# A change to a kernel

A Trainium2 kernel in Tile. Each change is traced through the code before it is run; then its result is given, and at the end why.

## The inputs

From the reference program:

~~~python
D_MODEL = 1024
BATCH = 1
SEQ = 512
DEPTH = 1
GRID_W = 64
CTX_LEN = 256
N_MIXERS = 4
D_FF = 4 * D_MODEL
N_MOD = 6
EPS = 1e-6
CONV_W = 3
HG_HEAD_DIM = 128
HG_HEADS = D_MODEL // HG_HEAD_DIM
HG_CHUNK = 32
S5_GROUP = 16
S5_GROUPS = D_MODEL // S5_GROUP
S5_STATE = 64
S5_DT_MIN = 1e-3
S5_DT_MAX = 1e-1
NA_HEADS = 16
NA_HEAD_DIM = D_MODEL // NA_HEADS
NA_ROWS = 8
NA_COLS = 16
NA_STRIP = 2 * NA_COLS
DEPTH_2 = 2
N_ATTN_HEADS = 8
HEAD_DIM = D_MODEL // 16
ATTN_DIM = N_ATTN_HEADS * HEAD_DIM
Q_BLOCK = 128
FORGET_BIAS_MEAN = 3.0
POOL_WINDOWS = (2, 4, 8, 16)
N_POOL_GROUPS = len(POOL_WINDOWS)
POOL_GROUP_DIM = D_MODEL // 8
POOL_DIM = N_POOL_GROUPS * POOL_GROUP_DIM
EVEN_IN_DIM = 3 * ATTN_DIM + N_ATTN_HEADS + POOL_DIM
EVEN_MIX_DIM = ATTN_DIM + POOL_DIM
CONV_DIM = D_MODEL
CONV_WIDTH = 31
D_FF_2 = 2816
FFN_CONV_WIDTH = 3
N_EVEN = (DEPTH_2 + 1) // 2
N_ODD = DEPTH_2 // 2
_drawn_inputs = setup_inputs
def setup_inputs(seed=0):
    out = dict(first_inputs(seed))
    for name, value in second_inputs(seed + 1).items():
        if name != "x":
            out[name + "_2"] = value
    return out
def setup_inputs(seed=0):
    import zlib
    import numpy as np
    out = dict(_drawn_inputs(seed))
    spreads = {}
    factors = {'norm_gains': 3.136,
     'even_q_norm_g_2': 6.268,
     'even_k_norm_g_2': 4.957,
     'odd_dw_b_2': 3.386,
     'odd_ln_b_2': 6.951,
     'ffn_conv_b_2': 3.341,
     'odd_norm_g_2': 3.405,
     'odd_ln_g_2': 3.218}
    for name, (base, spread) in spreads.items():
        noise = np.random.default_rng([zlib.crc32(name.encode()), seed]).standard_normal(out[name].shape)
        drawn = base * np.exp(spread * noise) if base else spread * noise
        out[name] = jnp.asarray(drawn.astype(out[name].dtype))
    for name, factor in factors.items():
        out[name] = (out[name] * factor).astype(out[name].dtype)
    return out
~~~

## The kernel

This version passes the check below. Parts that the changes do not touch are left out, as marked.

~~~python
import math
from contextlib import ExitStack
import concourse.bass as bass
import concourse.tile as tile
from concourse import mybir
from concourse._compat import with_exitstack
F32 = mybir.dt.float32
F32R = mybir.dt.float32r
I32 = mybir.dt.int32
AF = mybir.ActivationFunctionType
ALU = mybir.AluOpType
AX = mybir.AxisListType
P = 128
D = 1024
T = 512
KB = D // P
NT = T // P
EPS = 1e-6
NH = 8
DH = 64
DA = DH + 2
POOL_W = (2, 4, 8, 16)
FF = 2816
FB = FF // P
CW = 31
PAD = CW - 1
NLEAD = 7
N_STAGE = 3
N_SPLIT = 6
MASKED = -3.0e38
_COLS = [
# ... lines 32 to 37 left out
_OFF = {}
# ... lines 39 to 42 left out
NPAR = _n
SC_ORDER = [(KB * g + i) for i in range(KB) for g in (1, 2, 0)]
THIRDS = ((0, 11), (11, 22), (22, 32))
HALVES = ((0, 11), (11, 22))
def ksplit(k0, k1):
    n = -(-(k1 - k0) // 8)
    step = -(-(k1 - k0) // n)
    return [(k, min(k + step, k1)) for k in range(k0, k1, step)]
class Stream:
    def __init__(self, nc, pool, chunks, n_stage, n_split):
        self.nc, self.pool, self.chunks = nc, pool, chunks
        self.n_stage, self.n_split = n_stage, n_split
        self.staged, self.parts = {}, {}
        self.n_dma = self.n_cut = self.used = 0
        self.late = []
    def load(self, n):
        while self.n_dma < min(n, len(self.chunks)):
            ap = self.chunks[self.n_dma]
            w = ap.shape[-1]
            t = self.pool.tile([P, 1024], F32, tag="stage", name="stage", bufs=self.n_stage)
            self.nc.sync.dma_start(out=t[:, :w], in_=ap)
            self.staged[self.n_dma] = (t, w)
            self.n_dma += 1
    def cut(self, n, late=False):
        nc = self.nc
        while self.n_cut < min(n, len(self.chunks)):
            self.load(self.n_cut + 1)
            t, w = self.staged.pop(self.n_cut)
            hi = self.pool.tile([P, 1024], F32R, tag="whi", name="whi", bufs=self.n_split)
            lo = self.pool.tile([P, 1024], F32R, tag="wlo", name="wlo", bufs=self.n_split)
# ... lines 73 to 76 left out
        if not late:
            self.finish()
    def finish(self):
        for lo, t, hi in self.late:
            self.nc.vector.tensor_sub(lo, t, hi)
        self.late = []
        self.load(self.n_cut + self.n_stage)
    def take(self):
        self.cut(self.used + 1)
        p = self.parts.pop(self.used)
        self.used += 1
        return p
    def ahead(self, lag=1, late=False):
        self.cut(self.used + self.n_split - lag, late)
@with_exitstack
def fused(ctx: ExitStack, tc: tile.TileContext, a, out: bass.AP):
    nc = tc.nc
    V, S, PE, G = nc.vector, nc.scalar, nc.tensor, nc.gpsimd
    ctx.enter_context(tc.manual_schedule())
    const = ctx.enter_context(tc.tile_pool(name="const", bufs=1))
    xp = ctx.enter_context(tc.tile_pool(name="xp", bufs=1))
    yp = ctx.enter_context(tc.tile_pool(name="yp", bufs=8))
    xa = ctx.enter_context(tc.tile_pool(name="xa", bufs=16))
    wsp = ctx.enter_context(tc.tile_pool(name="wsp", bufs=1))
    wk = ctx.enter_context(tc.tile_pool(name="wk", bufs=7))
    small = ctx.enter_context(tc.tile_pool(name="small", bufs=2))
    psum = ctx.enter_context(tc.tile_pool(name="psum", bufs=8, space=bass.MemoryType.PSUM))
    def bank(name="ps"):
        return psum.tile([P, T], F32, tag="ps", name=name)
    def work(name="wk"):
        return wk.tile([P, T], F32, tag="wk", name=name)
# ... lines 108 to 114 left out
    def plan_mlp(w_in, w_out, parts, per, extra):
        n_in, total = 0, parts[-1][1]
        for k0, k1 in parts:
            upto = min(k1 + extra, total)
            for n in range(n_in * per, upto * per):
                chunks.append(w_in[n])
            n_in = max(n_in, upto)
            for n in range(KB):
                for p0, p1 in ksplit(k0, k1):
                    chunks.append(w_out[n][:, p0 * P:p1 * P])
# ... lines 125 to 142 left out
    W = Stream(nc, wsp, chunks, N_STAGE, N_SPLIT)
    cs = const.tile([P, KB], F32, name="cs")
    nc.sync.dma_start(out=cs, in_=a["c"])
    st = ExitStack()
    adap = st.enter_context(tc.tile_pool(name="adap", bufs=2))
    st1 = ExitStack()
    adap1 = st1.enter_context(tc.tile_pool(name="adap1", bufs=2))
    ada1 = {}
    N_ADA1 = 4
    def load_ada1(b):
        if b < KB:
            t = adap1.tile([P, 2, KB, P], F32, tag="ada1", name="ada1", bufs=N_ADA1)
            nc.sync.dma_start(out=t.rearrange("p m k c -> p (m k c)"), in_=a["ada1"][b])
            ada1[b] = t
    x = []
    for b in range(KB):
        t = xp.tile([P, T], F32, name=f"x{b}")
        nc.sync.dma_start(out=t, in_=a["x"][b])
        x.append(t)
    par = const.tile([P, NPAR], F32, name="par")
    for b in range(N_ADA1):
# ... lines 164 to 166 left out
        W.load(min(b + 1, N_STAGE))
    def col(name, j=0, n=1):
        o = _OFF[name] + j
        return par[:, o:o + n]
    ones = const.tile([P, P], F32, name="ones")
    V.memset(ones, 1.0)
    ident = const.tile([P, P], F32, name="ident")
    G.affine_select(out=ident, in_=ones, pattern=[[1, P]], base=0, channel_multiplier=-1,
                    compare_op=ALU.is_equal, fill=0.0)
    upper = const.tile([P, P], F32, name="upper")
    G.affine_select(out=upper, in_=ones, pattern=[[1, P]], base=0, channel_multiplier=-1,
                    compare_op=ALU.is_ge, fill=0.0)
    mask_f = const.tile([P, P], F32, name="mask_f")
    V.memset(mask_f, 0.0)
    G.affine_select(out=mask_f, in_=mask_f, pattern=[[-1, P]], base=0, channel_multiplier=1,
                    compare_op=ALU.is_ge, fill=MASKED)
    identr = const.tile([P, P], F32R, name="identr")
    V.tensor_copy(identr, ident)
    def rsqrt(src, n, scale, name, late=None, eps=True):
        v = src
        if eps:
            v = small.tile([P, 64], F32, tag="rv", name="rv")[:, :n]
            V.tensor_scalar(v, src, scale, EPS, op0=ALU.mult, op1=ALU.add)
        y = small.tile([P, 64], F32, tag=f"ry{name}", name="ry")[:, :n]
        V.tensor_scalar(y.bitcast(I32), v.bitcast(I32), 1, None, op0=ALU.logical_shift_right)
        hv = small.tile([P, 64], F32, tag="rh", name="rh")[:, :n]
        V.tensor_scalar(hv, v, -9.0 / 128.0, None, op0=ALU.mult)
        V.tensor_scalar(y.bitcast(I32), y.bitcast(I32), -1.0, float(0x5F3759DF), op0=ALU.mult, op1=ALU.add)
        t = small.tile([P, 64], F32, tag="rt", name="rt")[:, :n]
# ... lines 196 to 198 left out
        V.scalar_tensor_tensor(y, t, 5.0, y, op0=ALU.add, op1=ALU.mult)
        V.tensor_mul(t, y, y)
        V.tensor_scalar(y, y, 0.375, None, op0=ALU.mult)
# ... lines 202 to 204 left out
        V.scalar_tensor_tensor(y, t, 1.5, y, op0=ALU.add, op1=ALU.mult)
        return y
    class Sums:
        def __init__(self, slot):
            self.slot, self.acc, self.last = slot, None, None
        def _next(self):
            if self.acc is None:
                self.acc = wk.tile([P, T], F32, tag=f"acc{self.slot}", name="acc", bufs=1)
                return self.acc, False
            return work("term"), True
        def _add(self, t, last):
            if last:
                self.last = t
            else:
                V.tensor_add(self.acc, self.acc, t)
        def square(self, src, scale=1.0, later=False, last=False):
            t, more = self._next()
            S.activation(t, src, AF.Square, scale=scale)
            def end():
                if more:
                    self._add(t, last)
            return end if later else end()
        def product(self, u, g, w, last=False):
            t, more = self._next()
            V.scalar_tensor_tensor(t, u, g, w, op0=ALU.mult, op1=ALU.mult)
            if more:
                self._add(t, last)
        def plain(self, src, last=False):
            if self.acc is None:
                t, _ = self._next()
                S.copy(t, src)
            else:
                self._add(src, last)
    class Total:
        def __init__(self, m):
            self.m, self.ps = m, bank("ps_ss")
        def _products(self, t, o):
            for j in range(NT):
                PE.matmul(self.ps[:, o + j:o + j + 1], t[:, j * P:(j + 1) * P], ones[:, 0:1], start=True, stop=True)
        def begin(self):
            self._products(self.m.acc, 0)
            return self
        def copy(self):
            self.t = small.tile([P, NT], F32, tag="tot", name="tot", bufs=6)
            V.tensor_copy(self.t, self.ps[:, :NT])
            return self
        def last(self):
            self._products(self.m.last, NT)
            return self
        def end(self):
            V.tensor_add(self.t, self.t, self.ps[:, NT:2 * NT])
            return self.t
    def total(m):
        return Total(m).begin().copy().t
    def first_norm(tots, late=None):
        for t in tots:
            t.last()
        return rsqrt(tots[0].end(), NT, 1.0 / D, "n", late)
    def mean_eps(sxx):
        t = small.tile([P, NT], F32, tag="sxx", name="sxx")
        V.tensor_scalar(t, sxx, 1.0 / D, EPS, op0=ALU.mult, op1=ALU.add)
        return t
    def second_norm(r, tots, sxx):
        sxy, syy = tots[1].t, tots[2].t
        v = small.tile([P, NT], F32, tag="tn", name="tn")
        V.tensor_mul(v, r, syy)
        V.scalar_tensor_tensor(v, sxy, 2.0, v, op0=ALU.mult, op1=ALU.add)
        V.tensor_mul(v, v, r)
        V.scalar_tensor_tensor(v, v, 1.0 / D, sxx, op0=ALU.mult, op1=ALU.add)
        return rsqrt(v, NT, 1.0, "m", eps=False)
    def turned(r):
        ps = bank("ps_bc")
        for j in range(NT):
            PE.transpose(ps[:, j * P:(j + 1) * P], r[:, j:j + 1].to_broadcast([P, P]), ident)
        return ps
    def kept(ps):
        t = wk.tile([P, T], F32, tag="rbc", name="rbc", bufs=2)
        S.copy(t, ps)
        return t
    def spread(r):
        return kept(turned(r))
    def warm(n, src):
        ps = bank("ps_w")
        for _ in range(n):
            PE.matmul(ps, identr, src[0], start=True, stop=True)
    def part_pair(name, pool=None, tag="xa"):
        pool = pool or xa
        return (pool.tile([P, T], F32R, tag=tag, name=name + "h"), pool.tile([P, T], F32R, tag=tag, name=name + "l"))
    def cut_value(dst, src):
        S.copy(dst[0], src)
        V.tensor_sub(dst[1], src, dst[0].bitcast(F32))
    def cut_scaled(dst, src, g, p=P):
        S.activation(dst[0][:p], src, AF.Copy, scale=g)
        V.scalar_tensor_tensor(dst[1][:p], src, g, dst[0][:p].bitcast(F32), op0=ALU.mult, op1=ALU.subtract)
    def prod3(ps, w, o, act, first, last):
        hi, lo = w[0][:, o:o + P], w[1][:, o:o + P]
        PE.matmul(ps, hi, act[0], start=first, stop=False)
        PE.matmul(ps, hi, act[1], start=False, stop=False)
        PE.matmul(ps, lo, act[0], start=False, stop=last)
    def in_block(acts, between=None):
        w, ps = W.take(), bank()
        for k in range(KB):
            if between and k == KB - 1:
                between()
            prod3(ps, w, k * P, acts[k], k == 0, k == KB - 1)
        return ps
    def lead_blocks(acts_of, n):
# ... lines 312 to 325 left out
        return pss
    def out_block(acts, k0, k1, between=None):
        ps = bank()
        for p0, p1 in ksplit(k0, k1):
            w = W.take()
            for k in range(p0, p1):
                if between and k == k1 - 1:
                    between()
                prod3(ps, w, (k - p0) * P, acts[k], k == k0, k == k1 - 1)
        return ps
    mod = const.tile([P, 48], F32, name="mod")
    S.activation(cs, cs, AF.Silu)
    N_DVE = 4
    scale1 = const.tile([P, KB], F32, name="scale1")
    ah, mod_acc, mod_ps = {}, {}, {}
    def mod1_rows(b):
        if b >= KB:
            return
        t = ada1[b]
        acc = adap1.tile([P, 2, P], F32, tag="adacc0", name="adacc1", bufs=3)
        V.tensor_scalar(acc, t[:, :, 0, :], cs[:, 0:1], None, op0=ALU.mult)
        for k in range(1, N_DVE):
            V.scalar_tensor_tensor(acc, t[:, :, k, :], cs[:, k:k + 1], acc, op0=ALU.mult, op1=ALU.add)
        mod_acc.setdefault(b, []).append(acc)
    def mod1_rows2(b):
        if b >= KB:
            return
        t = ada1[b]
        acc = adap1.tile([P, 2, P], F32, tag="adacc1", name="adacc1", bufs=3)
        S.activation(acc, t[:, :, N_DVE, :], AF.Copy, scale=cs[:, N_DVE:N_DVE + 1])
        for k in range(N_DVE + 1, KB):
            pr = adap1.tile([P, 2, P], F32, tag="adapr", name="adapr", bufs=3)
            S.activation(pr, t[:, :, k, :], AF.Copy, scale=cs[:, k:k + 1])
            G.tensor_add(acc, acc, pr)
        mod_acc.setdefault(b, []).append(acc)
    def mod1_sum(b):
        ps = bank("ps_mod")
        for m in range(2):
            for i, acc in enumerate(mod_acc[b]):
                PE.matmul(ps[:, m:m + 1], acc[:, m, :], ones[:, 0:1], start=(i == 0), stop=(i == 1))
        del mod_acc[b], ada1[b]
        mod_ps[b] = ps
    def mod1_end(b):
        ps = mod_ps.pop(b)
        for m in range(2):
            V.tensor_add(mod[:, m * KB + b:m * KB + b + 1], ps[:, m:m + 1], col("ada_b", m * KB + b))
        V.scalar_tensor_tensor(scale1[:, b:b + 1], mod[:, KB + b:KB + b + 1], 1.0, col("g_pre", b),
                               op0=ALU.add, op1=ALU.mult)
        W.load(b + N_ADA1)
        load_ada1(b + N_ADA1)
    def normed(src, rbc):
        t = work("mt")
        V.tensor_mul(t, src, rbc)
        return t
    def modulated(t, sc, sh, b):
        av = work("mv")
        S.activation(av, t, AF.Identity, bias=sh, scale=sc)
        dst = part_pair(f"a{b}")
        S.copy(dst[0], av)
        return dst, av
    def modulated_first(t, sc, sh, b):
        dst = part_pair(f"a{b}")
        S.activation(dst[0], t, AF.Identity, bias=sh, scale=sc)
        av = work("mv")
        S.activation(av, t, AF.Identity, bias=sh, scale=sc)
        return dst, av
    def second_part(pair, v):
        V.tensor_sub(pair[1], v, pair[0].bitcast(F32))
        return pair
    def mod1(b):
        t = normed(x[b], rb)
        mod1_end(b)
        return modulated(t, scale1[:, b:b + 1], mod[:, b:b + 1], b)
# ... lines 399 to 403 left out
    sxx = total(nx)
    rb = spread(rsqrt(sxx, NT, 1.0 / D, "n"))
    sxx = mean_eps(sxx)
    mod1_sum(0)
# ... lines 408 to 410 left out
    for b in range(1, 3):
        mod1_rows(b)
        mod1_rows2(b)
    pss = [bank() for _ in range(NLEAD)]
    for b in range(KB):
        w = W.take()
        for n in range(NLEAD):
            prod3(pss[n], w, n * P, ah[b], b == 0, b == KB - 1)
            if b == 0 and n == 1:
                mod1_sum(1)
                m = mod1(1)
                W.cut(2)
                ah[1] = second_part(*m)
            if n == 4 and b + 2 < KB:
                mod1_sum(b + 2)
        if b + 2 < KB:
# ... lines 427 to 430 left out
            ah[b + 2] = second_part(*m)
        else:
            W.cut(W.used + 3)
    st1.close()
    st_u = ExitStack()
    ua = st_u.enter_context(tc.tile_pool(name="ua", bufs=16))
    ada2 = {}
    N_ADA2 = 32
    def load_ada2(i):
        if i < N_ADA2:
            t = adap.tile([P, 2, T], F32, tag="ada2", name="ada2", bufs=2)
            nc.sync.dma_start(out=t.rearrange("p k c -> p (k c)"), in_=a["ada2"][i])
            ada2[i] = t
    adacc = {}
    ada_next = [0]
    def step_ada2():
# ... lines 447 to 450 left out
        g, q = divmod(i, 4)
        t = ada2.pop(i)
        if q == 0:
            adacc[g] = adap.tile([P, T], F32, tag="adacc2", name="adacc2", bufs=2)
        acc = adacc[g]
        for kk in range(2):
            k = 2 * q + kk
            if k == 0:
                V.tensor_scalar(acc, t[:, 0, :], cs[:, 0:1], None, op0=ALU.mult)
            else:
                V.scalar_tensor_tensor(acc, t[:, kk, :], cs[:, k:k + 1], acc, op0=ALU.mult, op1=ALU.add)
        load_ada2(i + 2)
        if q == 3:
            full.append((g, blocks[0]))
    full, blocks = [], [0]
    def end_ada2(wait=2):
        blocks[0] += 1
        while full and blocks[0] >= full[0][1] + wait:
            g = full.pop(0)[0]
            acc = adacc.pop(g)
            ps = bank("ps_mod2")
            for j in range(4):
                PE.matmul(ps[:, j:j + 1], acc[:, j * P:(j + 1) * P], ones[:, 0:1], start=True, stop=True)
            o = 2 * KB + 4 * g
            V.tensor_add(mod[:, o:o + 4], ps[:, :4], col("ada_b", o, 4))
    for i in range(2):
        load_ada2(i)
    W.load(W.n_cut + 2)
    u1 = {}
    def conv3(i, pc, pv, pb):
        c_sb = work("c_sb")
        S.copy(c_sb, pc)
        cv = work("cv")
        V.tensor_mul(cv, pv, c_sb)
        o = work("cvo")
        S.activation(o, cv, AF.Copy, scale=col("sc_conv", KB + i))
        V.scalar_tensor_tensor(o[:, 1:], cv[:, :T - 1], col("sc_conv", i), o[:, 1:], op0=ALU.mult, op1=ALU.add)
        V.scalar_tensor_tensor(o[:, :T - 1], cv[:, 1:], col("sc_conv", 2 * KB + i), o[:, :T - 1],
                               op0=ALU.mult, op1=ALU.add)
        V.tensor_mul(o, o, pb)
        u1[i] = part_pair(f"u{i}", ua, "ua")
        cut_value(u1[i], o)
    conv3(0, *pss[0:3])
    conv3(1, *pss[3:6])
    todo = list(pss[6:])
    acts = [ah[k] for k in range(KB)]
    i = 2
    for n in range(len(SC_ORDER) - NLEAD):
        todo.append(in_block(acts))
        end_ada2()
        if len(todo) == 3:
            conv3(i, *todo)
            todo, i = [], i + 1
        W.ahead()
        for _ in range(2 if n % 4 == 3 else 1):
            step_ada2()
    gate1 = const.tile([P, KB], F32, name="gate1")
# ... lines 508 to 511 left out
    def y_sums(b, gate, src):
        g, last = gate[:, b:b + 1], b == KB - 1
        ny.square(src, last=last)
        nxy.product(src, g, x[b], last=last)
        nyy.square(src, g, last=last)
    def begin_totals():
        tots.extend(Total(n).begin() for n in (ny, nxy, nyy))
        for t in tots:
            t.copy()
    for b in range(KB):
        ps = in_block(acts, begin_totals if b == KB - 1 else None)
        if b < KB - 1:
            end_ada2(2 if b < KB - 2 else 0)
        if b == 0:
            V.tensor_mul(gate1, mod[:, 2 * KB:3 * KB], col("g_post", 0, KB))
        y[b] = yp.tile([P, 8 * DA], F32, tag="y", name="y")
        if b < KB - 1:
            W.ahead(1 if b < KB - 2 else 0)
        y_sums(b, gate1, ps)
        S.copy(y[b][:, :T], ps)
        if ada_next[0] < 24:
            step_ada2()
        if b == KB - 2:
            scale2 = const.tile([P, KB], F32, name="scale2")
            V.scalar_tensor_tensor(scale2, mod[:, 4 * KB:5 * KB], 1.0, col("g_pre_ff", 0, KB),
                                   op0=ALU.add, op1=ALU.mult)
    def ends():
        for t in tots[1:]:
            t.end()
    warm(6, u1[0])
    r1 = first_norm(tots, ends)
    rb = turned(r1)
    warm(9, u1[0])
    rb2 = turned(second_norm(r1, tots, sxx))
    warm(10, u1[0])
    st_u.close()
    def residual(b, gate, rb):
        t = normed(y[b][:, :T], rb)
        V.scalar_tensor_tensor(x[b], t, gate[:, b:b + 1], x[b], op0=ALU.mult, op1=ALU.add)
    hp = st.enter_context(tc.tile_pool(name="hp", bufs=24))
    hid = {}
    def relu2(n, ps):
        r = work("r")
        S.activation(r, ps, AF.Relu)
        sq = work("r2")
        V.tensor_mul(sq, r, r)
        hid[n] = part_pair(f"h{n}", hp, "hp")
        cut_value(hid[n], sq)
    ah, cur = {}, {}
    def mod2_a(k):
        if k < KB:
            residual(k, gate1, rb)
    def mod2_b(k):
        if k < KB:
            f = modulated if k else modulated_first
            cur[k] = f(normed(x[k], rb2), scale2[:, k:k + 1], mod[:, 3 * KB + k:3 * KB + k + 1], k)
    def mod2_c(k):
        mod2_a(k + 1)
        ah[k] = second_part(*cur.pop(k))
        mod2_b(k + 1)
        return ah[k]
    lead = 5
    mod2_a(0)
    mod2_b(0)
    for n, ps in enumerate(lead_blocks(mod2_c, lead)):
        relu2(n, ps)
        W.ahead(lead - 1 - n)
    acts = [ah[k] for k in range(KB)]
    n_in = lead
    y = {}
    nx, ny, nxy, nyy = Sums(3), Sums(0), Sums(1), Sums(2)
    gate2 = const.tile([P, KB], F32, name="gate2")
    for part, (k0, k1) in enumerate(THIRDS):
        upto = min(k1 + 1, THIRDS[-1][1])
        while n_in < upto:
            relu2(n_in, in_block(acts))
            W.ahead()
            n_in += 1
            end_ada2()
            step_ada2()
        if part == 1:
            V.tensor_mul(gate2, mod[:, 5 * KB:6 * KB], col("g_post_ff", 0, KB))
            for b in range(KB):
                nx.square(x[b])
        tots = []
        for b in range(KB):
            end = part == len(THIRDS) - 1 and b == KB - 1
            ps = out_block(hid, k0, k1, begin_totals if end else None)
            if part == 0:
                y[b] = yp.tile([P, 8 * DA], F32, tag="y", name="y")
                S.copy(y[b][:, :T], ps)
            else:
                V.tensor_add(y[b][:, :T], y[b][:, :T], ps)
            if part == 2 and b == 1:
                sx = mean_eps(total(nx))
            last = part == len(THIRDS) - 1
            if not end:
                W.ahead()
            if last:
                y_sums(b, gate2, y[b][:, :T])
    warm(6, hid[31])
    r1 = first_norm(tots)
    rb_ps = turned(r1)
    rb = kept(rb_ps)
    ends()
    warm(7, hid[31])
    st.close()
    xs = {}
    def to_even_a(b):
        if b < KB:
            residual(b, gate2, rb if b else rb_ps)
            xs[b] = part_pair(f"e{b}")
            S.activation(xs[b][0], x[b], AF.Copy, scale=col("g_even", b))
    def to_even(b):
        to_even_a(b + 1)
        V.scalar_tensor_tensor(xs[b][1], x[b], col("g_even", b), xs[b][0].bitcast(F32), op0=ALU.mult, op1=ALU.subtract)
    st = ExitStack()
    at = st.enter_context(tc.tile_pool(name="at", bufs=1))
    def tok_prod(pss, w, kk, k):
        for tt in range(NT):
            s = slice(tt * P, (tt + 1) * P)
            hi, lo = w[0][:, kk * T:(kk + 1) * T], w[1][:, kk * T:(kk + 1) * T]
            PE.matmul(pss[tt], xs[k][0][:, s], hi, start=(k == 0), stop=False)
            PE.matmul(pss[tt], xs[k][0][:, s], lo, start=False, stop=False)
            PE.matmul(pss[tt], xs[k][1][:, s], hi, start=False, stop=(k == KB - 1))
    pss = [bank() for _ in range(2 * NT)]
    to_even_a(0)
    for q in range(4):
# ... lines 640 to 644 left out
        if q == 2:
            maskr = at.tile([P, P], F32R, name="maskr")
            V.tensor_copy(maskr, mask_f)
            wf = at.tile([P, KB * NH], F32, name="wf")
            nc.sync.dma_start(out=wf, in_=a["w_f"])
            wfh = at.tile([P, KB * NH], F32R, name="wfh")
            wfl = at.tile([P, KB * NH], F32R, name="wfl")
            S.copy(wfh, wf)
            V.tensor_sub(wfl, wf, wfh.bitcast(F32))
        if q == 1:
            rtok = second_norm(r1, tots, sx)
        W.ahead(2)
    qk, ssqk = [], at.tile([P, 2 * NT * NH], F32, name="ssqk")
    for i, ps in enumerate(pss):
        t = yp.tile([P, NH, DA], F32, tag="y", name="qk")
        src = ps.rearrange("p (h d) -> p h d", h=NH)
        S.copy(t[:, :, :DH], src)
        sq = work("qsq").rearrange("p (h d) -> p h d", h=NH)
        S.activation(sq, src, AF.Square)
        V.tensor_reduce(ssqk[:, i * NH:(i + 1) * NH], sq, axis=AX.X, op=ALU.add)
        qk.append(t)
    qt, kt = qk[:NT], qk[NT:]
    pf = bank("ps_f")
    for k in range(KB):
        c = slice(k * NH, (k + 1) * NH)
        PE.matmul(pf[:NH], wfh[:, c], xs[k][0], start=(k == 0), stop=False)
        PE.matmul(pf[:NH], wfh[:, c], xs[k][1], start=False, stop=False)
        PE.matmul(pf[:NH], wfl[:, c], xs[k][0], start=False, stop=(k == KB - 1))
    fr = work("fr")
    S.copy(fr[:NH], pf[:NH])
    def gates():
        ps = bank("ps_ft")
        for tt in range(NT):
            PE.transpose(ps[:, tt * NH:(tt + 1) * NH], fr[:NH, tt * P:(tt + 1) * P], ident[:NH, :NH])
        fl = at.tile([P, NT * NH], F32, name="fl")
        for tt in range(NT):
            s = slice(tt * NH, (tt + 1) * NH)
            V.scalar_tensor_tensor(fl[:, s], ps[:, s], rtok[:, tt:tt + 1], col("bf", 0, NH), op0=ALU.mult, op1=ALU.add)
        fe = at.tile([P, NT * NH], F32, name="fe")
        S.activation(fe, fl, AF.Abs)
        S.activation(fe, fe, AF.Exp, scale=-1.0)
        S.activation(fe, fe, AF.Ln, bias=1.0)
        V.scalar_tensor_tensor(fl, fl, 0.0, fe, op0=ALU.min, op1=ALU.subtract)
        return fl
    def by_token(t, n):
        return t.unsqueeze(2).to_broadcast([P, NT, n])
    rr = at.tile([P, NT], F32, name="rr")
# ... lines 692 to 696 left out
    for i in range(2):
        s = rqk[:, i * NT * NH:(i + 1) * NT * NH].rearrange("p (t h) -> p t h", h=NH)
        V.tensor_mul(s, s, by_token(rtok, NH))
    V.tensor_scalar(rqk[:, :NT * NH], rqk[:, :NT * NH], 1.0 / math.sqrt(DH), None, op0=ALU.mult)
    for i, t in enumerate(qk):
        r = rqk[:, i * NH:(i + 1) * NH].unsqueeze(2).to_broadcast([P, NH, DH])
        V.tensor_mul(t[:, :, :DH], t[:, :, :DH], r)
    def heads_pair(c):
        return tuple(at.tile([P, T], F32R, tag=f"ma{c}{p}", name="ma") for p in "hl")
    rb = spread(rtok)
    mix = {}
    acts = [xs[k] for k in range(KB)]
    mixed = {}
    for g, w in reversed(list(enumerate(POOL_W))):
        ps = in_block(acts)
        u = work("u")
        V.tensor_mul(u, ps, rb)
        W.ahead()
        if g == 3:
            fl = gates()
        s = u
        step = 1
        while step < w:
            s2 = work("us")
            V.tensor_add(s2[:, step:], s[:, step:], s[:, :T - step])
            V.tensor_copy(s2[:, :step], s[:, :step])
            s, step = s2, 2 * step
        m = work("um")
        V.scalar_tensor_tensor(m, s, 1.0 / w, u, op0=ALU.mult, op1=ALU.subtract)
        V.tensor_mul(m[:, :16], s[:, :16], col("inv", 16 * g, 16))
        V.tensor_sub(m[:, :16], m[:, :16], u[:, :16])
        mixed[g] = heads_pair(g)
        cut_value(mixed[g], m)
    def sum_gates():
        pc = bank("ps_c")
        for tt in range(NT):
            o = pc[:, tt * NH:(tt + 1) * NH]
            for i in range(tt):
                PE.matmul(o, ones, fl[:, i * NH:(i + 1) * NH], start=(i == 0), stop=False)
            PE.matmul(o, upper, fl[:, tt * NH:(tt + 1) * NH], start=(tt == 0), stop=True)
        for tt in range(NT):
            c = pc[:, tt * NH:(tt + 1) * NH].unsqueeze(2)
            V.tensor_copy(qt[tt][:, :, DH:DH + 1], c)
            G.memset(qt[tt][:, :, DH + 1:DA], 1.0)
            G.memset(kt[tt][:, :, DH:DH + 1], 1.0)
            V.tensor_scalar(kt[tt][:, :, DH + 1:DA], c, -1.0, None, op0=ALU.mult)
    QT = {}
    def prep(h):
# ... lines 745 to 747 left out
        if h == 0:
            place = [at.tile([P, NT, T], F32R, tag=t, name=t) for t in ("pth", "ptl")]
        for n, (ts_, g, nm) in enumerate(((qt, "qg", "q"), (kt, "kg", "k"))):
            ps = bank("ps_t")
            for tt in range(NT):
                PE.transpose(ps[:DA, tt * P:(tt + 1) * P], ts_[tt][:, h, :], ident)
            dst = part_pair(nm) if h else tuple(t[:, n, :] for t in place)
            cut_scaled(dst, ps[:DA, :], col(g)[:DA], DA)
            r.append(dst)
        QT[h] = r
    pv = [bank() for _ in range(NT)]
    for q in range(4):
        w = W.take()
        for kk in range(2):
            tok_prod(pv, w, kk, 2 * q + kk)
        if q == 2:
            sum_gates()
            prep(0)
        W.ahead(1 if q < 3 else 0)
    vs = []
    def cut_values():
        for tt in range(NT):
            v = (at.tile([P, T], F32R, name=f"vh{tt}"), at.tile([P, T], F32R, name=f"vl{tt}"))
            cut_scaled(v, pv[tt], rtok[:, tt:tt + 1])
            vs.append(v)
    prob = {}
    AT = {0: (0, 3 * P), 1: (1, 0), 2: (0, 0), 3: (2, 0)}
    def tri(name):
        b = [bank(name) for _ in range(3)]
        return [b[AT[i][0]][:, AT[i][1]:AT[i][1] + (i + 1) * P] for i in range(NT)]
    def scores(h):
        (qh, ql), (kh, kl) = QT.pop(h)
        pss = tri("ps_s")
        nm = small.tile([P, NT], F32, tag="nm", name="nm")
        for i in range(NT):
            n = (i + 1) * P
            s = slice(i * P, n)
            ps = pss[i]
            PE.matmul(ps, qh[:DA, s], kh[:DA, :n], start=True, stop=False)
            PE.matmul(ps, qh[:DA, s], kl[:DA, :n], start=False, stop=False)
            PE.matmul(ps, ql[:DA, s], kh[:DA, :n], start=False, stop=False)
            PE.matmul(ps[:, s], identr, maskr, start=False, stop=True)
        for i, ps in enumerate(pss):
            V.tensor_reduce(nm[:, i:i + 1], ps, axis=AX.X, op=ALU.max, negate=True)
        prob[h] = (pss, nm)
    def exps(h):
        pss, nm = prob[h]
        l = small.tile([P, NT], F32, tag="l", name="l")
        ts = []
        for i in range(NT):
            p = at.tile([P, (i + 1) * P], F32, tag=f"p{i}", name="p", bufs=2)
            S.activation(p, pss[i], AF.Exp, bias=nm[:, i:i + 1], accum_out=l[:, i:i + 1])
            ts.append(p)
        V.reciprocal(l, l)
        prob[h] = (ts, l)
    def shares(h):
        ts, l = prob[h]
        for i, p in enumerate(ts):
            S.activation(p, p, AF.Copy, scale=l[:, i:i + 1])
        prob[h] = ts
    PT = {}
    def turn(h):
        if h < 0:
            return
        th, tl = [at.tile([P, NT, T], F32R, tag=t, name=t) for t in ("pth", "ptl")]
        pss = tri("ps_p")
        for i, p in enumerate(prob.pop(h)):
            for j in range(i + 1):
                PE.transpose(pss[i][:, j * P:(j + 1) * P], p[:, j * P:(j + 1) * P], ident)
        for i in range(NT):
            src = pss[i].rearrange("p (j q) -> p j q", q=P)
            dh, dl = th[:, :i + 1, i * P:(i + 1) * P], tl[:, :i + 1, i * P:(i + 1) * P]
            S.copy(dh, src)
            V.tensor_sub(dl, src, dh.bitcast(F32))
        PT[h] = (th, tl)
    mixa = {}
    def values(h):
        if h < 0:
            return
        th, tl = PT.pop(h)
        ps = bank("ps_o")
        c, r = h // 2, h % 2
        cc = slice(c * P, (c + 1) * P)
# ... lines 831 to 838 left out
        rows = slice(r * DH, (r + 1) * DH)
        dh, dl = mixa[c][0][rows], mixa[c][1][rows]
        S.copy(dh, ps[rows])
        V.tensor_sub(dl, ps[rows], dh.bitcast(F32))
    def pool_out():
        w = W.take()
        for g in reversed(range(4)):
            ps = bank("ps_y")
            prod3(ps, w, g * P, mixed[g], True, True)
            mix[4 + g] = part_pair(f"mp{g}")
            cut_scaled(mix[4 + g], ps, col("pool_scale", g))
        W.ahead()
    def half_out(b):
        if b % 2 == 0:
            half_out.w = W.take()
        ps = bank()
        for k in range(4):
            prod3(ps, half_out.w, ((b % 2) * 4 + k) * P, mix[4 + k], k == 0, k == 3)
        V.tensor_add(x[b], x[b], ps)
        if b % 2 == 1:
            W.ahead()
    for h in range(NH):
        scores(h)
# ... lines 862 to 866 left out
        if h == 0:
            pool_out()
        else:
            half_out(h - 1)
        shares(h)
        values(h - 1)
    nxt = {"n": Sums(0), "x": {}}
    def residual_next(b, ps, gain):
        V.tensor_add(x[b], x[b], ps)
        n = nxt["x"][b] = part_pair(f"n{b}")
        g = col(gain, b)
        S.activation(n[0], x[b], AF.Copy, scale=g)
        square = nxt["n"].square(x[b], later=True)
        finish_next()
        def end():
            V.scalar_tensor_tensor(n[1], x[b], g, n[0].bitcast(F32), op0=ALU.mult, op1=ALU.subtract)
            square()
        nxt["end"] = end
    def finish_next():
        end = nxt.pop("end", None)
        if end:
            end()
    turn(NH - 1)
    half_out(KB - 1)
    ws = [W.take(), W.take()]
    lead = [bank() for _ in range(4)]
    def att_out(b, ps, k, w):
        prod3(ps, w, ((b % 2) * 4 + k) * P, mixa[k], k == 0, k == 3)
# ... lines 895 to 898 left out
    for b in range(KB):
        if b < 4:
            ps = lead[b]
            att_out(b, ps, 3, ws[b // 2])
        else:
            if b % 2 == 0:
                w = W.take()
            ps = bank()
            for k in range(4):
                att_out(b, ps, k, w)
        if b % 2 == 1 and b > 1:
            W.ahead(0, True)
        residual_next(b, ps, "g_ffn0")
        if b == KB - 1:
            finish_next()
        W.finish()
    st.close()
    def ffn(l, next_gain):
        nonlocal nxt
        st = ExitStack()
        hp = st.enter_context(tc.tile_pool(name=f"hp{l}", bufs=24))
# ... lines 920 to 923 left out
        hid = {}
        def pair(n, pg, pv, rb):
            both = []
            for ps, j in ((pg, n), (pv, FB + n)):
                z = work("z")
                V.tensor_mul(z, ps, rb)
                o = work("zo")
                S.activation(o, z, AF.Identity, bias=col(fcb, j), scale=col(fcw, 2 * 2 * FB + j))
                both.append((z, o, j))
            for s in (1, 2):
                for z, o, j in both:
                    V.scalar_tensor_tensor(o[:, s:], z[:, :T - s], col(fcw, (2 - s) * 2 * FB + j), o[:, s:],
                                           op0=ALU.mult, op1=ALU.add)
            g, v = both[0][1], both[1][1]
            S.activation(g, g, AF.Silu)
            V.tensor_mul(v, v, g)
            hid[n] = part_pair(f"f{n}", hp, "hp")
            cut_value(hid[n], v)
        n_in = 0
        for part, (k0, k1) in enumerate(HALVES):
            upto = min(k1 + 1, FB)
            if n_in == 0:
                def act_of(k):
                    nonlocal rb
                    if k == 1:
                        W.ahead(4)
                    elif k == KB - 1:
                        rb = rsqrt(total(norm), NT, 1.0 / D, "n")
                    return acts[k]
                rb = None
                ps = lead_blocks(act_of, 4)
                rb = spread(rb)
                pair(0, ps[0], ps[1], rb)
                W.ahead(2)
                pair(1, ps[2], ps[3], rb)
                W.ahead(0)
                n_in = 2
            while n_in < upto:
                pg, pv = in_block(acts), in_block(acts)
                pair(n_in, pg, pv, rb)
                W.ahead()
                n_in += 1
            for b in range(KB):
                ps = out_block(hid, k0, k1)
                if part == 0:
                    V.tensor_add(x[b], x[b], ps)
                elif next_gain:
                    residual_next(b, ps, next_gain)
                    if b == KB - 1:
                        finish_next()
                else:
                    V.tensor_add(x[b], x[b], ps)
                    nc.sync.dma_start(out=out[b], in_=x[b])
                W.ahead()
        st.close()
    ffn(0, "g_odd")
    st = ExitStack()
    cp = st.enter_context(tc.tile_pool(name="cp", bufs=2))
    acts = [nxt["x"][k] for k in range(KB)]
    norm = nxt["n"]
    nxt = {"n": Sums(0), "x": {}}
    N_DIAG = 14
    n_pe = [14] * 7 + [28]
    whi = cp.tile([P, CW * KB], F32R, name="dwh", bufs=1)
    wlo = cp.tile([P, CW * KB], F32R, name="dwl", bufs=1)
    S.copy(whi, col("dw_w", 0, CW * KB))
    V.tensor_sub(wlo, col("dw_w", 0, CW * KB), whi.bitcast(F32))
    wh32, wl32 = whi.bitcast(F32), wlo.bitcast(F32)
    mean = const.tile([P, P], F32, name="mean")
    V.memset(mean, -1.0 / P)
    touch = small.tile([P, 1], F32, tag="touch", name="touch")
    V.memset(touch, 0.0)
    pivot = cp.tile([P, T], F32R, name="pivot", bufs=1)
    n1, n2 = Sums(1), Sums(2)
    cu = {}
    def glu(i, pa, pg, rb):
        t = work("gt")
        V.tensor_mul(t, pg, rb)
        S.activation(t, t, AF.Sigmoid)
        va = work("ga")
        V.tensor_mul(va, pa, rb)
        u = cp.tile([P, PAD + T], F32, tag="cu", name="cu")
        G.memset(u[:, :PAD], 0.0)
        V.tensor_mul(u[:, PAD:], va, t)
        uh = cp.tile([P, PAD + T], F32R, tag="cuh", name="cuh")
        ul = cp.tile([P, PAD + T], F32R, tag="cul", name="cul")
        S.copy(uh, u)
        V.tensor_sub(ul, u, uh.bitcast(F32))
        cu[i] = (u, uh, ul)
    y = {}
    def diagonal(j):
        dh = cp.tile([P, P], F32R, tag="dh", name="dh", bufs=N_DIAG)
        dl = cp.tile([P, P], F32R, tag="dl", name="dl", bufs=N_DIAG)
        S.activation(dh, ident, AF.Copy, scale=wh32[:, j:j + 1])
        S.activation(dl, ident, AF.Copy, scale=wl32[:, j:j + 1])
        return dh, dl
    ps_dw, early = {}, {}
    def prepare(i):
        early[i] = [diagonal(i * CW + k) for k in range(min(N_DIAG, n_pe[i]))]
    def taps(i, between=None):
        _, uh, ul = cu[i]
        ps = ps_dw[i] = bank("ps_dw")
        n, res = n_pe[i], None
        for k in range(n):
            if between and k == n - 6:
                res = between()
            dh, dl = early[i][k] if k < N_DIAG else diagonal(i * CW + k)
            s = slice(k, k + T)
            PE.matmul(ps, dh, uh[:, s], start=(k == 0), stop=False)
            PE.matmul(ps, dh, ul[:, s], start=False, stop=False)
            PE.matmul(ps, dl, uh[:, s], start=False, stop=(i == 0 and k == n - 1))
        if i > 0:
            PE.matmul(ps, identr, pivot, start=False, stop=True)
        return res
    def dwconv(i):
        u, ps, n = cu.pop(i)[0], ps_dw.pop(i), n_pe[i]
        o = yp.tile([P, 8 * DA], F32, tag="y", name="y")[:, :T]
        def tap(k):
            return u[:, k:k + T], col("dw_w", i * CW + k)
        o2 = work("o2")
        u_n, w_n = tap(n)
        V.tensor_scalar(o2, u_n, w_n, col("dw_b", i), op0=ALU.mult, op1=ALU.add)
        V.scalar_tensor_tensor(o2, *tap(n + 1), o2, op0=ALU.mult, op1=ALU.add)
        if i == KB - 1:
            for k in range(n + 2, CW):
                V.scalar_tensor_tensor(o2, *tap(k), o2, op0=ALU.mult, op1=ALU.add)
            V.tensor_add(o, o2, ps)
        else:
            for m, k in enumerate(range(n + 2, CW)):
                t = o2 if m % 2 else o
                V.scalar_tensor_tensor(t, *tap(k), t if m else ps, op0=ALU.mult, op1=ALU.add)
            V.tensor_add(o, o, o2)
        y[i] = o
        if i > 0:
            ln_sums(i)
    def ln_sums(i):
        last = i == KB - 1
        n1.plain(y[i], last=last)
        n2.square(y[i], last=last)
    def make_pivot():
        ps = bank("ps_mu")
        PE.matmul(ps, mean, y[0], start=True, stop=True)
        S.copy(pivot, ps)
        V.tensor_add(y[0], y[0], pivot.bitcast(F32))
        ln_sums(0)
    rb = None
    for i in range(KB):
        pa = in_block(acts)
        if rb is None:
            r = rsqrt(total(norm), NT, 1.0 / D, "n")
        pg = in_block(acts)
        if rb is None:
            rb = spread(r)
        glu(i, pa, pg, rb)
        W.ahead()
        if i == 2:
            make_pivot()
        if i > 0:
            taps(i - 1)
        prepare(i)
        if i > 0:
            dwconv(i - 1)
    def begin_sums():
        return [Total(n).begin().copy() for n in (n1, n2)]
    sums = taps(KB - 1, begin_sums)
    S.activation(touch, touch, AF.Silu)
    dwconv(KB - 1)
    warm(8, acts[0])
    s1, s2 = [n.last().end() for n in sums]
    nm = small.tile([P, NT], F32, tag="lm", name="lm")
    V.tensor_scalar(nm, s1, -1.0 / D, None, op0=ALU.mult)
    sq = small.tile([P, NT], F32, tag="lq", name="lq")
    V.tensor_scalar(sq, s2, 1.0 / D, EPS, op0=ALU.mult, op1=ALU.add)
    var = small.tile([P, NT], F32, tag="lv", name="lv")
    V.tensor_mul(var, nm, nm)
    V.scalar_tensor_tensor(var, var, -1.0, sq, op0=ALU.mult, op1=ALU.add)
    r = rsqrt(var, NT, 1.0, "n", eps=False)
    warm(8, acts[0])
    rb = turned(r)
    V.tensor_mul(nm, nm, r)
    nb = turned(nm)
    warm(8, acts[0])
    sl = {}
    st.close()
    slp = st.enter_context(tc.tile_pool(name="slp", bufs=16))
    cur = {}
    def ln_a(i):
        if i < KB:
            t = work("lt")
            V.tensor_mul(t, y[i], rb)
            V.tensor_add(t, t, nb)
            sl[i] = part_pair(f"s{i}", slp, "sl")
            if i == 0:
                S.activation(sl[i][0], t, AF.Silu, bias=col("ln_b", i), scale=col("ln_g", i))
            S.activation(t, t, AF.Silu, bias=col("ln_b", i), scale=col("ln_g", i))
            if i > 0:
                S.copy(sl[i][0], t)
            cur[i] = t
    def ln_b(i):
        ln_a(i + 1)
        return second_part(sl[i], cur.pop(i))
    lead = 4
    ln_a(0)
    pss = lead_blocks(ln_b, lead)
    acts = [sl[k] for k in range(KB)]
    for b in range(KB):
        ps = pss[b] if b < lead else in_block(acts)
        W.ahead(max(lead - 1 - b, 0), True)
        residual_next(b, ps, "g_ffn1")
        if b == KB - 1:
            finish_next()
        W.finish()
    st.close()
    ffn(1, None)
def _blocks(w):
    k, n = w.shape
    return w.reshape(k // P, P, n // P, P).transpose(2, 1, 0, 3).reshape(n // P, P, k)
def _columns(v):
    return v.reshape(-1, P).T
def _layout(np, i):
# ... lines 1144 to 1152 left out
    r["ada1"] = ada[:, :, :2].transpose(3, 1, 2, 0, 4).reshape(KB, P, 2 * KB * P)
    rest = f["ada_w"][0][:, 2 * D:].reshape(4, 2, P, 8, T)
    r["ada2"] = rest.transpose(3, 0, 2, 1, 4).reshape(32, P, 2 * T)
    r["mlp_in"] = _blocks(f["mlp_w_in"][0])
    r["mlp_out"] = _blocks(f["mlp_w_out"][0])
    w = f["even_w_in_2"][0]
    for n, name in enumerate(("w_q", "w_k", "w_v")):
        s = w[:, n * T:(n + 1) * T].reshape(4, 2, P, T)
        r[name] = s.transpose(0, 2, 1, 3).reshape(4, P, 2 * T)
# ... lines 1162 to 1175 left out
    inv = np.zeros((4, 16), np.float32)
    for g, w in enumerate(POOL_W):
        inv[g] = 1.0 / np.minimum(np.arange(1, 17), w)
    cols = {
# ... lines 1180 to 1182 left out
        "g_ffn1": _columns(f["ffn_norm_g_2"][1]), "pool_scale": _columns(f["even_pool_scale_2"][0]),
        "dw_w": f["odd_dw_w_2"][0].reshape(CW, KB, P).transpose(2, 1, 0).reshape(P, KB * CW),
        "dw_b": _columns(f["odd_dw_b_2"][0]), "ln_g": _columns(f["odd_ln_g_2"][0]), "ln_b": _columns(f["odd_ln_b_2"][0]),
        "bf": np.broadcast_to(f["even_b_f_2"][0][None], (P, NH)),
        "inv": np.broadcast_to(inv.reshape(1, 64), (P, 64)),
    }
    for n, name in enumerate(("g_pre", "g_post", "g_pre_ff", "g_post_ff")):
        cols[name] = _columns(f["norm_gains"][0, n])
    for name, src in (("qg", "even_q_norm_g_2"), ("kg", "even_k_norm_g_2")):
        g = f[src][0]
        cols[name] = np.concatenate([g, one, np.zeros(P - DA, np.float32)])[:, None]
    for l in range(2):
        cols[f"fcw{l}"] = _columns(f["ffn_conv_w_2"][l])
# ... lines 1196 to 1198 left out
def kernel(**inputs):
# ... lines 1200 to 1207 left out
    for name, v in laid.items():
        arrays[f"in_{name}"] = v
        args[name] = nc.dram_tensor(f"in_{name}", v.shape, _mybir.dt.from_np(v.dtype), kind="ExternalInput").ap()
    out = nc.dram_tensor("out_0", (KB, P, T), F32, kind="ExternalOutput").ap()
# ... lines 1212 to 1217 left out
~~~

## The check

Each version is built for the chip and then run in the instruction-level simulator with its race detector on. The run must end, and the outputs must be finite and agree with the reference within bounds. A version can fail by a data race, a semaphore race, a deadlock, NaN or inf, wrong values, a read of memory that it has not written, or a refusal by the build. The simulator fills memory that was never written with NaN and refuses most reads of bytes that still belong to an earlier tile. Tile gives a tile its slot at its first write; tiles of one tag take their slots in the order in which the code first writes them, while other ready work may be reordered; a deadlock over slots is found when the kernel is built. The race detector takes semaphore waits and drains, with what follows from them, as order. Queue order serves between TensorE's matmuls and transposes, except in the row-tile case below; on another engine it does not order a compute instruction's write after an earlier compute instruction's read, whatever the distance. It also counts as data races, when nothing orders them, two engines on one PSUM bank and 32-partition quadrant, reads included; two matmuls from different row tiles of one tiling mode into one bank and quadrant; and two Pool instructions in which different Q7 cores both read or both write the same 16 partitions, the cores being counted from each operand's start partition. A wait on an engine's compute instruction covers its earlier compute instructions. Most reads of SBUF or PSUM bytes last written under another tensor's name are refused, padding included.

## Change 1, to the kernel above

~~~diff
--- before.py
+++ after.py
@@ -983,7 +983,7 @@
     norm = nxt["n"]
     nxt = {"n": Sums(0), "x": {}}
     N_DIAG = 14
-    n_pe = [14] * 7 + [28]
+    n_pe, n_pool = [10]*6+[12,20], [8]*7+[6]
     whi = cp.tile([P, CW * KB], F32R, name="dwh", bufs=1)
     wlo = cp.tile([P, CW * KB], F32R, name="dwl", bufs=1)
     S.copy(whi, col("dw_w", 0, CW * KB))
@@ -996,20 +996,36 @@
     pivot = cp.tile([P, T], F32R, name="pivot", bufs=1)
     n1, n2 = Sums(1), Sums(2)
     cu = {}
+    def tap(i, k):
+        return cu[i][0][:, k:k + T], col("dw_w", i * CW + k)
+    po, o2s = {}, {}
+    def pool_first(i):
+        po[i] = cp.tile([P, T], F32, tag="po", name="po")
+        return po[i]
+    def pool_tap(i, k):
+        u, w = tap(i, k)
+        pr = cp.tile([P, T], F32, tag="pr", name="pr", bufs=3)
+        S.activation(pr, u, AF.Copy, scale=w)
+        G.tensor_add(po[i], po[i], pr)
     def glu(i, pa, pg, rb):
-        t = work("gt")
-        V.tensor_mul(t, pg, rb)
-        S.activation(t, t, AF.Sigmoid)
+        V.tensor_mul(pg, pg, rb)
+        S.activation(pg, pg, AF.Sigmoid)
         va = work("ga")
         V.tensor_mul(va, pa, rb)
-        u = cp.tile([P, PAD + T], F32, tag="cu", name="cu")
+        u = cp.tile([P, PAD + T], F32, tag="cu", name="cu", bufs=3)
         G.memset(u[:, :PAD], 0.0)
-        V.tensor_mul(u[:, PAD:], va, t)
+        V.tensor_mul(u[:, PAD:], va, pg)
+        W.ahead(1, True)
         uh = cp.tile([P, PAD + T], F32R, tag="cuh", name="cuh")
         ul = cp.tile([P, PAD + T], F32R, tag="cul", name="cul")
         S.copy(uh, u)
+        W.finish()
         V.tensor_sub(ul, u, uh.bitcast(F32))
         cu[i] = (u, uh, ul)
+        u, w = tap(i, n_pe[i] + n_pool[i])
+        o2s[i] = bank("o2")
+        S.activation(o2s[i], u, AF.Copy, scale=w)
+        G.tensor_scalar(pool_first(i), *tap(i, n_pe[i]), col("dw_b", i), op0=ALU.mult, op1=ALU.add)
     y = {}
     def diagonal(j):
         dh = cp.tile([P, P], F32R, tag="dh", name="dh", bufs=N_DIAG)
@@ -1019,42 +1035,49 @@
         return dh, dl
     ps_dw, early = {}, {}
     def prepare(i):
-        early[i] = [diagonal(i * CW + k) for k in range(min(N_DIAG, n_pe[i]))]
-    def taps(i, between=None):
+        diags = early.setdefault(i, [])
+        k, n = n_pe[i] + 1, n_pe[i] + n_pool[i]
+        for j in range(max(min(N_DIAG, n_pe[i]), n - k)):
+            if len(diags) < min(N_DIAG, n_pe[i]):
+                diags.append(diagonal(i * CW + len(diags)))
+            if k + j < n:
+                pool_tap(i, k + j)
+    def taps(i, k0=0, k1=CW, between=None):
         _, uh, ul = cu[i]
-        ps = ps_dw[i] = bank("ps_dw")
-        n, res = n_pe[i], None
-        for k in range(n):
-            if between and k == n - 6:
+        if k0 == 0:
+            ps_dw[i] = bank("ps_dw")
+        ps, n, res = ps_dw[i], n_pe[i], None
+        for k in range(k0, min(k1, n)):
+            if between and k == k0 + 1:
                 res = between()
             dh, dl = early[i][k] if k < N_DIAG else diagonal(i * CW + k)
             s = slice(k, k + T)
             PE.matmul(ps, dh, uh[:, s], start=(k == 0), stop=False)
             PE.matmul(ps, dh, ul[:, s], start=False, stop=False)
-            PE.matmul(ps, dl, uh[:, s], start=False, stop=(i == 0 and k == n - 1))
-        if i > 0:
+            PE.matmul(ps, dl, uh[:, s], start=False, stop=(i < 2 and k == n - 1))
+        if i > 1 and k1 >= n:
             PE.matmul(ps, identr, pivot, start=False, stop=True)
         return res
-    def dwconv(i):
-        u, ps, n = cu.pop(i)[0], ps_dw.pop(i), n_pe[i]
+    def dwconv(i, k0=0, k1=CW):
+        ps, n = ps_dw[i], n_pe[i] + n_pool[i]
+        o2 = o2s[i]
+        rest = list(range(n + 1, CW))
+        for m, k in list(enumerate(rest[:-1]))[k0:k1]:
+            t = ps if m % 2 and i < KB - 1 else o2
+            V.scalar_tensor_tensor(t, *tap(i, k), t, op0=ALU.mult, op1=ALU.add)
+        if k1 < CW:
+            return
         o = yp.tile([P, 8 * DA], F32, tag="y", name="y")[:, :T]
-        def tap(k):
-            return u[:, k:k + T], col("dw_w", i * CW + k)
-        o2 = work("o2")
-        u_n, w_n = tap(n)
-        V.tensor_scalar(o2, u_n, w_n, col("dw_b", i), op0=ALU.mult, op1=ALU.add)
-        V.scalar_tensor_tensor(o2, *tap(n + 1), o2, op0=ALU.mult, op1=ALU.add)
-        if i == KB - 1:
-            for k in range(n + 2, CW):
-                V.scalar_tensor_tensor(o2, *tap(k), o2, op0=ALU.mult, op1=ALU.add)
-            V.tensor_add(o, o2, ps)
-        else:
-            for m, k in enumerate(range(n + 2, CW)):
-                t = o2 if m % 2 else o
-                V.scalar_tensor_tensor(t, *tap(k), t if m else ps, op0=ALU.mult, op1=ALU.add)
-            V.tensor_add(o, o, o2)
+        V.tensor_add(o2, o2, po.pop(i))
+        V.scalar_tensor_tensor(o, *tap(i, rest[-1]), o2, op0=ALU.mult, op1=ALU.add)
+        V.tensor_add(o, o, ps)
+        del cu[i]
         y[i] = o
-        if i > 0:
+        if i == 1:
+            V.tensor_add(o, o, pivot.bitcast(F32))
+        if i == KB - 2:
+            ln_sums(i - 1)
+        if i > 0 and i != KB - 3:
             ln_sums(i)
     def ln_sums(i):
         last = i == KB - 1
@@ -1067,6 +1090,7 @@
         V.tensor_add(y[0], y[0], pivot.bitcast(F32))
         ln_sums(0)
     rb = None
+    early[0] = [diagonal(j) for j in range(n_pe[0])]
     for i in range(KB):
         pa = in_block(acts)
         if rb is None:
@@ -1075,17 +1099,21 @@
         if rb is None:
             rb = spread(r)
         glu(i, pa, pg, rb)
-        W.ahead()
+        if i == KB - 1:
+            dwconv(i - 2, 8)
+        W.ahead(0)
+        if i > 0:
+            taps(i - 1)
         if i == 2:
             make_pivot()
+        prepare(i)
+        if i == KB - 1:
+            taps(i, 0, 16)
         if i > 0:
-            taps(i - 1)
-        prepare(i)
-        if i > 0:
-            dwconv(i - 1)
+            dwconv(i - 1, 0, 8 if i == KB - 2 else CW)
     def begin_sums():
         return [Total(n).begin().copy() for n in (n1, n2)]
-    sums = taps(KB - 1, begin_sums)
+    sums = taps(KB - 1, 16, CW, begin_sums)
     S.activation(touch, touch, AF.Silu)
     dwconv(KB - 1)
     warm(8, acts[0])
~~~

### Trace

1. Hunks, in order.
 - `n_pe, n_pool = [10]*6+[12,20], [8]*7+[6]`: tap counts for PE and Pool.
 - New `tap`, `pool_first`, `pool_tap`: cp tags `po` (bufs 2) and `pr` (bufs 3).
 - `glu`: gate work moves in place into the PSUM tile `pg`; `cu` gets 3 buffers; `W.ahead(1, True)` and `W.finish()` are interleaved; `o2s[i]` is a PSUM bank first written by ScalarE; `po[i]` is started on Pool.
 - `prepare`, `taps`, `dwconv`: split ranges, sums kept in PSUM, pivot by matmul only for i > 1, reordered `ln_sums`.
 - Loop: `early[0]` built ahead, `W.ahead(0)`, `taps` before `make_pivot`, `dwconv(5)` split over two trips, `taps(7)` split.

2. Tap coverage. For i=0..5, PE takes k=0..9, `pool_first` k=10 with the bias, `pool_tap` k=11..17, `o2s` k=18, and `rest` is 19..30. That makes 31 with no repeats. For i=6: PE 0..11, Pool 12..19, o2 20, rest 21..30. For i=7: PE 0..19, Pool 20..25, o2 26, rest 27..30. `prepare(i)` loops max(min(14,n_pe), n_pool-1) times, which reaches every Pool tap (7, or 5 for i=7) and every early diagonal (10, 12 or 14). For i=0 `early.setdefault` returns the ten already made, so none is doubled.

3. Split of `dwconv(5)`. At i=6 the call is `dwconv(5, 0, 8)`: `rest[:-1]` has 11 entries, 8 run, and `k1 < CW` returns. At i=7 `dwconv(5, 8)` runs the other 3 and the tail, with `m` kept by `enumerate` before slicing. `cu[5]` is deleted only in the tail. Every tap is used once.

4. Pivot. Is the pivot read before it is written? At i=2 the order is `taps(1)` (no pivot, as `i < 2` puts stop on its own last product), `make_pivot`, `dwconv(1)`, which adds `pivot` to `o`. `taps(2)` comes at i=3. `y[0]` gets it in `make_pivot`. For i=7, `taps(7, 0, 16)` has `k1=16 < 20`, so no pivot product; the second call adds it once, with stop. All eight blocks get the same shift, which the layer norm cancels.

5. `ln_sums`. Order is 0 (in `make_pivot`), 1, 2, 3, 4; `dwconv(5)` skips it; `dwconv(6)` calls 5 and then 6; 7 is last. `begin_sums` runs at `k == k0 + 1 == 17` in the second `taps(7)` call, after `dwconv(6)` in the code, so `acc` already holds blocks 0..6 when `_products` reads it, and `m.last` is block 7.

6. PSUM operands. `V.tensor_mul(pg, pg, rb)` has one PSUM input, as `rb` is the SBUF copy from `kept`. `V.tensor_mul(u[:, PAD:], va, pg)`: `va` is SBUF. In `dwconv`, `t` is the only PSUM input beside the SBUF `u`; `V.tensor_add(o2, o2, po.pop(i))` and `V.tensor_add(o, o, ps)` have one each. The Trainium skill's PSUM page allows VectorE at most one PSUM tensor input and 4-byte writes from VectorE and ScalarE; all are fp32. Pool touches only `po`, `pr`, `u` and `par`, all SBUF, so the rule that GpSimd cannot reach PSUM is kept.

7. Accumulation bits. `taps(7)` is broken between k=15 and k=16, with `begin_sums` matmuls using start=True in between. `bank()` is a whole [128, 512] fp32 tile, 2 KiB, so those clear another bank's bits. VectorE writes to `ps` come only after the stop of that group, and no matmul follows into it.

8. Stream slots. `W.ahead(0)` leaves n_cut = used+6. Two `in_block` calls make that used+4, so the late `ahead(1)` cuts one chunk (two at i=0, after ffn's lag 1), within the 3 staged. No `take` falls before `W.finish()`. `ahead(0)` then needs one more of 6 slots, freed by the `pg` products just issued. Lines of `cut` are left out; the printed `late` path already serves elsewhere.

9. Slots of `po`. Question: with bufs 2, does `po[7]` block? In `glu(7)`, `po[5]` is still to be read by `dwconv(5, 8)`, which comes later in the code, and `po[6]` is live. So the Pool `tensor_scalar` must wait for VectorE's `V.tensor_add(o2, o2, po.pop(5))`. That VectorE work needs `o2s[5]`, `ps_dw[5]`, `cu[5]` and Pool adds of trip 5, all earlier. The VectorE instructions ahead of it in `glu(7)` need `pa`, `pg`, the memset on Pool (issued before the stalled instruction), the stream copies and `uh`. None needs `po[7]`. So it is a stall without a cycle.

10. Other slots on trip 7. `cu[5..7]` are three tiles in 3 slots; `cu[4]` ended in trip 5. `cuh[5]` ended with `taps(5)` in trip 6. PSUM at `o2s[7]`: live are `o2s[5]`, `ps_dw[5]`, `o2s[6]`, plus `pa`/`pg` draining; at most 6, then `ps_dw[6]` and `ps_dw[7]`. Even if slots rotated, `o2s[7]` would take `o2s[5]`'s and wait on `dwconv(5, 8)`, which needs nothing later on ScalarE. Diagonals: `prepare(7)` writes 14 after `taps(6)` has been issued; k=14, 15 reuse slots of k=0, 1, whose products precede them.

11. Space. cp holds 1984 (dwh, dwl) + 2048 (pivot) + 7·2168 + 28·512 + 2·2048 + 3·2048 = 43784 bytes plus small padding. `ffn` opens `hp` of 24·2048 = 49152 over the same outer pools, so the peak is not raised.

12. Pool neighbours. The `po[i]` chain reads and writes partitions from start 0 on every operand, so each core meets only its own 16 partitions. `pr` passes ScalarE to Pool through three slots, and Tile places the semaphores. `G.memset(u[:, :PAD])` and the VectorE product fill all 542 columns before `uh` or any tap reads `u`.

13. Weighing. No fault was found. The riskiest new access is the first write of `po[7]` while `po[5]` is unread; `dwconv(i - 2, 8)`, free of any dependence on it, closes that. The remaining doubt is whether the builder orders this stall as traced. The version is expected to pass.

Verdict before the run: it passes the check (chance of passing: 77 in 100).

### Result

The version passed the check.

## Why change 1 passed

A near version deadlocked:

~~~text
DeadlockException: Deadlock detected!
Tile stage_9294 (needed by I-9295, InstDMACopy from kernel.py::63) is waiting for a slot of tag 'stage' (without tag= or offset=, a tile's tag is its name) of pool 'wsp' (bufs=3); all of that tag's slots are held by stage_9081, stage_9135, stage_9137.
Tile dh_9192 (needed by I-9194, InstActivation from kernel.py::1033) is waiting for a slot of tag 'dh' (without tag= or offset=, a tile's tag is its name) of pool 'cp' (bufs=10); all of that tag's slots are held by dh_9152, dh_9156, dh_9160, dh_9164, dh_9168, dh_9172, dh_9176, dh_9180, dh_9184, dh_9188.
[cut]
~~~

From that version to this one:

~~~diff
--- before.py
+++ after.py
@@ -983,6 +983,6 @@
     norm = nxt["n"]
     nxt = {"n": Sums(0), "x": {}}
-    N_DIAG = 10
-    n_pe, n_pool = [11]+[9]*4+[11,13,20], [8]*7+[6]
+    N_DIAG = 14
+    n_pe, n_pool = [10]*6+[12,20], [8]*7+[6]
     whi = cp.tile([P, CW * KB], F32R, name="dwh", bufs=1)
     wlo = cp.tile([P, CW * KB], F32R, name="dwl", bufs=1)
@@ -1059,12 +1059,14 @@
             PE.matmul(ps, identr, pivot, start=False, stop=True)
         return res
-    def dwconv(i):
-        ps, n = ps_dw.pop(i), n_pe[i] + n_pool[i]
-        o = yp.tile([P, 8 * DA], F32, tag="y", name="y")[:, :T]
-        o2 = o2s.pop(i)
+    def dwconv(i, k0=0, k1=CW):
+        ps, n = ps_dw[i], n_pe[i] + n_pool[i]
+        o2 = o2s[i]
         rest = list(range(n + 1, CW))
-        for m, k in enumerate(rest[:-1]):
+        for m, k in list(enumerate(rest[:-1]))[k0:k1]:
             t = ps if m % 2 and i < KB - 1 else o2
             V.scalar_tensor_tensor(t, *tap(i, k), t, op0=ALU.mult, op1=ALU.add)
+        if k1 < CW:
+            return
+        o = yp.tile([P, 8 * DA], F32, tag="y", name="y")[:, :T]
         V.tensor_add(o2, o2, po.pop(i))
         V.scalar_tensor_tensor(o, *tap(i, rest[-1]), o2, op0=ALU.mult, op1=ALU.add)
@@ -1074,5 +1076,7 @@
         if i == 1:
             V.tensor_add(o, o, pivot.bitcast(F32))
-        if i > 0:
+        if i == KB - 2:
+            ln_sums(i - 1)
+        if i > 0 and i != KB - 3:
             ln_sums(i)
     def ln_sums(i):
@@ -1096,4 +1100,6 @@
             rb = spread(r)
         glu(i, pa, pg, rb)
+        if i == KB - 1:
+            dwconv(i - 2, 8)
         W.ahead(0)
         if i > 0:
@@ -1105,5 +1111,5 @@
             taps(i, 0, 16)
         if i > 0:
-            dwconv(i - 1)
+            dwconv(i - 1, 0, 8 if i == KB - 2 else CW)
     def begin_sums():
         return [Total(n).begin().copy() for n in (n1, n2)]
~~~

The fragile place is `early[0] = [diagonal(j) for j in range(n_pe[0])]`. It has no `min(N_DIAG, ...)`, and `dh` has `bufs=N_DIAG`. The products that free those slots come only in `taps(0)`, on trip i=1, after `glu(0)` has used ScalarE. The list must therefore fit the slots at once.

Here `n_pe` begins `[10]*6` and `N_DIAG = 14`, so ten tiles fit. Later blocks are bounded in `prepare` by `min(N_DIAG, n_pe[i])`.

The near version had `N_DIAG = 10` with `n_pe` beginning `[11]`, and the `early[0]` line does not differ. Eleven diagonals met ten slots. The message shows this: the holders `dh_9152` to `dh_9188` are ten tiles spaced by 4, and `dh_9192`, needed by I-9194, is the next one. Each `diagonal` makes two tiles and two activations, so that spacing fits eleven uninterrupted calls.

ScalarE's I-9194 could not go until `taps(0)` freed a slot, and `taps(0)` needs `uh` from the later `S.copy(uh, u)`. The `stage` wait is likely secondary. One half of the deciding rule, that a tile waits until a slot of its tag is free, is in the message; the other half, that under `tc.manual_schedule()` the waiting instruction holds up what is written after it on its engine, here `S.copy(uh, u)`, is not; that call and the counts are in the code. The build found the cycle, so that version gave no program for a chip.

The trace in hindsight. The forecast was right. The pass was reached without testing the place the near version broke: step 2 counts ten diagonals for i=0, but step 10 tests `dh` slots only for i=7, and no step sets the unbounded `early[0]` list against `bufs=N_DIAG`.

Step 7 is wrong on one point: "`taps(7)` is broken between k=15 and k=16, with `begin_sums` matmuls using start=True in between". The call sits at `k == k0 + 1`, which is 17, so those matmuls fall between k=16 and k=17. The bank argument still holds.

The run settles step 13's doubt: the `po[7]` stall of step 9 makes no cycle. Step 8 rested partly on left-out lines of `cut`.

To carry over. When a change builds a list of tiles of one tag ahead of their first consumer, compare the list's length with that tag's `bufs`, above all where a sibling path carries a `min` and the new line does not.
